# A change to a kernel

A Trainium2 kernel in raw Bass. Each change is traced through the code before it is run; then its result is given, and at the end why.

## The inputs

From the reference program:

~~~python
D_MODEL = 1024
BATCH = 1
SEQ = 256
DEPTH = 2
N_MIXERS = 2
N_HEADS = 8
HEAD_DIM = D_MODEL // N_HEADS
ATTN_WIDTH = N_HEADS * HEAD_DIM
BLOCK = 256
TOPK_BLOCKS = 3
QUERY_CHUNK = 32
CONV_WIDTH = 3
D_FF = int(math.ceil((8 * D_MODEL / 3) / 256) * 256)
N_ATTN_LAYERS = (DEPTH + 1) // 2
N_CONV_LAYERS = DEPTH // 2
EPS = 1e-6
N_A_LAYERS = DEPTH // 2
N_B_LAYERS = DEPTH - N_A_LAYERS
MIX_W = D_MODEL
MEM_LEN = 256
MEM_HEADS = 4
MEM_HEAD_DIM = 64
MEM_W = MEM_HEADS * MEM_HEAD_DIM
SEQ_MIX_W = MIX_W - MEM_W
HGRN_EXPAND = 128
HGRN_HEADS = SEQ_MIX_W // HGRN_EXPAND
HGRN_DK = HGRN_EXPAND
HGRN_DV = SEQ_MIX_W // HGRN_HEADS
HGRN_CHUNK = 64
SB_HEAD_DIM = 64
SB_HEADS = SEQ_MIX_W // SB_HEAD_DIM
SB_BLOCK = 128
A_IN_W = 4 * SEQ_MIX_W + MEM_W
B_IN_W = SEQ_MIX_W + MEM_W
N_GROUPS = 4
EXPERTS_PER_GROUP = 4
N_EXPERTS = N_GROUPS * EXPERTS_PER_GROUP
TOP_K_IN_GROUP = 2
D_EXPERT = 256
DEEPNORM_ALPHA = (2 * DEPTH) ** 0.25
DEEPNORM_BETA = (8 * DEPTH) ** -0.25
def setup_inputs(seed=0):
    out = dict(first_inputs(seed))
    for name, value in second_inputs(seed + 1).items():
        if name != "x":
            out[name + "_2"] = value
    return out
def setup_inputs(seed=0):
    import zlib
    import numpy as np
    out = dict(_drawn_inputs(seed))
    spreads = {}
    factors = {'norm_mix': 3.464,
     'norm_ffn': 4.515,
     'q_gain': 8.0,
     'k_gain': 8.0,
     'mem_2': 3.461,
     'a_gnorm_2': 8.0,
     'w_mem_kv_2': 2.999,
     'b_group_2': 8.0,
     'b_router_2': 8.0}
    for name, (base, spread) in spreads.items():
        noise = np.random.default_rng([zlib.crc32(name.encode()), seed]).standard_normal(out[name].shape)
        drawn = base * np.exp(spread * noise) if base else spread * noise
        out[name] = __import__('jax').numpy.asarray(drawn.astype(out[name].dtype))
    for name, factor in factors.items():
        out[name] = (out[name] * factor).astype(out[name].dtype)
    return out
~~~

## The kernel

This version passes the check below. Parts that the changes do not touch are left out, as marked.

~~~python
import math
from contextlib import ExitStack, contextmanager
import concourse.bass as bass
from concourse import mybir
F32 = mybir.dt.float32
F32R = mybir.dt.float32r
U8 = mybir.dt.uint8
I32 = mybir.dt.int32
ALU = mybir.AluOpType
ACT = mybir.ActivationFunctionType
AX = mybir.AxisListType
P = 128
S = 256
TT = S // P
D = 1024
KT = D // P
NC = 512
UK = 4
RAW = 6
SPL = 3
# ... lines 21 to 26 left out
GRP = 4
NTILE = NEXP + GRP
MIX = 768
HG = MIX // P
# ... lines 31 to 34 left out
class Count:
    def __init__(self, sem):
        self.sem, self.n, self.per, self.it = sem, 0, 0, None
    def value(self, ahead=0):
        return self.n + ahead if self.it is None else self.it * self.per + (self.n + ahead)
    def up(self, by=1):
        self.n += by
        return self.value()
# ... lines 43 to 52 left out
def narrow_units():
    out = {}
    for name, ws in (("a_in", (512, 512, 512, 512, 512, 512, 256)),):
        for i, w in enumerate(ws):
# ... lines 57 to 59 left out
def stream_plan():
# ... lines 61 to 64 left out
        plan[name] = at
        at += units
# ... lines 67 to 73 stand in the diff
    ctx = ExitStack()
    with ctx:
# ... lines 76 to 82 left out
        xs = sb("x_rows", [P, TT, D])
        hh = sb("h_high", [P, KT, S], F32R)
        hl = sb("h_low", [P, KT, S], F32R)
        FT = sb("features", [P, 20, S])
        features_at = nc.sbuf_base - 20 * S * 4
# ... lines 88 to 94 stand in the diff
        ident = sb("ident", [P, P])
        ones = sb("ones", [P, P])
# ... lines 97 to 107 left out
        rwr = sb("router_parts", [P, KT, 40], F32R)
        rwh, rwl = rwr[:, :, 0:20], rwr[:, :, 20:40]
# ... lines 110 to 122 left out
        lnv = W[:, 0:8 * 256].rearrange("p (g n) -> p g n", g=2)
        mstrict = W[:, 8 * 256:8 * 256 + 384]
# ... lines 125 to 131 stand in the diff
        sel_over = rt[:, 1536:1792].rearrange("p (t s) -> p t s", t=TT)
        sel_turned = tv[:, :, :].rearrange("p t d -> p (t d)")[:, 0:1280].rearrange("p (w t s) -> p w t s", w=GRP + 1, t=TT)
        slot_gate = rt[:, 384:384 + NTILE]
        group_hot = rt[:, 320:328].rearrange("p (t g) -> p t g", t=TT)
        in_windows = FT[:, :, :].rearrange("p (w a) t -> p w (a t)", a=4).rearrange("p w (k s) -> p w k s", s=P)
        ps = ctx.enter_context(nc.psum_tensor("ps", [P, 8, 512], F32))
# ... lines 138 to 198 left out
        router_ready = sem("router_ready")
        rw_high = sem("rw_high")
        rw_low = sem("rw_low")
        router_sums = sem("router_sums")
# ... lines 203 to 208 left out
        sel_ready = sem("sel_ready")
        rows_high = sem("rows_high")
        rows_low = sem("rows_low")
        gathered = sem("gathered")
        gather_taken = sem("gather_taken")
        window_high = sem("window_high")
        window_ready = sem("window_ready")
# ... lines 216 to 247 left out
        def moba_wave(w):
# ... lines 249 to 254 left out
            return dict(heads=heads, w=3 * P, spans=((0, P), (P, 3 * P)), turns=((0, 0), (P, P), (2 * P, 2 * P)),
                        blk=2 * w, nb=2, rows=P, turned=[W[:, o * 256:o * 256 + 1024].rearrange("p (a c) -> p a c", a=2) for o in (16, 20)])
        def mem_wave(l, w):
            heads = []
            for a in range(2):
                r = slice(64 * a, 64 * a + 64)
# ... lines 261 to 267 left out
            return dict(heads=heads, w=4 * P, spans=((0, S), (S, 2 * S)),
                        turns=((0, 0), (P, 2 * P), (2 * P, P), (3 * P, 3 * P)), blk=HG + w, nb=1, rows=64,
# ... lines 270 to 310 left out
            return x[:, 2 * a:2 * a + 2, :]
        def two_outs(a):
# ... lines 313 to 318 stand in the diff
        def _(sp):
# ... lines 320 to 338 left out
            def load(src_a, src_b, dst_a, dst_b, j=0):
                u = n[0] + j
                slot = u % RAW
                if u >= RAW or hsp.it is not None:
# ... lines 343 to 358 left out
            def gate_up(wg, wu, c0, j):
                g, u = (w.rearrange("(k p) n -> p k n", p=P) for w in (wg, wu))
                for q, k in enumerate((0, UK)):
# ... lines 362 to 385 left out
            def moe(layer):
                wg, wu = (A[name][layer].rearrange("e d f -> (e d) f") for name in ("w_gate_2", "w_up_2"))
                wd = A["w_down_2"][layer].rearrange("e f d -> (e f) d")
                def gu(e, j):
                    g, u = (w[bass.ds(e * D, D), :].rearrange("(k p) n -> p k n", p=P) for w in (wg, wu))
                    for q, k in enumerate((0, UK)):
# ... lines 392 to 460 left out
        def _(pool):
# ... lines 462 to 476 left out
            def gate_rows(layer):
                for g, c0 in enumerate((2 * D, 5 * D)):
                    pool.dma_start(gb[:, g, :], A["b_ada"][layer:layer + 1, c0:c0 + D].to_broadcast([P, D])) \
# ... lines 480 to 491 left out
            def ln_rows(kind, layer):
                pool.dma_start(lnv[:, 0, :], A[f"ln_{kind}_g_2"][layer:layer + 1, :].to_broadcast([P, D])) \
                    .then_inc(row_loaded, 16)
                pool.dma_start(lnv[:, 1, :], A[f"ln_{kind}_b_2"][layer:layer + 1, :].to_broadcast([P, D])) \
# ... lines 496 to 510 left out
            pst, lnd = Count(pool_step), Count(ln_applied)
            def apply_rows(turns):
# ... lines 513 to 519 stand in the diff
                    pool.wait_ge(pool_step, pst.up())
                    pool.tensor_tensor(xs[:, t, :], xs[:, t, :], lnv[:, 1, :], ALU.add).then_inc(ln_applied if t else pool_step, 1)
# ... lines 522 to 531 left out
        def _(act):
# ... lines 533 to 537 left out
            def split(j=0, waited=False):
                u = n[0] + j
                if u >= LIMIT:
                    return
                w = widths.get(u, NC)
                loaded = 32 * (u // RAW + 1)
                act.wait_ge(raw_loaded[u % RAW], loaded if hsp.it is None else hsp.it * 32 + loaded)
                if u >= SPL and not waited:
                    act.wait_ge(unit_used, used.up())
                act.activation(wh[u % SPL][:, :, 0:w], raw[u % RAW][:, :, 0:w], ACT.Copy).then_inc(h_split, 1)
                hsp.up()
            def ahead(upto):
                while n[0] < upto + SPL:
                    split()
# ... lines 552 to 557 left out
            def root_of(src, width, eps):
                act.activation(st[:, 2:4], src, ACT.Sqrt, bias=eps_col[eps], scale=1.0 / width).then_inc(root_ready, 1)
# ... lines 560 to 564 left out
            def ln_stats():
                root_table()
                act.wait_ge(stat_ready, stat.up())
                act.activation(st[:, 2:3], st[:, 57:58], ACT.Sqrt, bias=eps_col[LN_EPS]).then_inc(root_ready, 1)
                act.wait_ge(root_ready, rtr.up())
            def ln_rest(scale0=True):
                if scale0:
                    act.wait_ge(stat_ready, stat.up())
                    act.activation(xs[:, 0, :], xs[:, 0, :], ACT.Identity, bias=st[:, 6:7], scale=st[:, 4:5]).then_inc(scaled0, 1)
                    act.wait_ge(scaled0, sc0.up())
                act.wait_ge(stat_ready, stat.up())
                act.activation(st[:, 3:4], st[:, 59:60], ACT.Sqrt, bias=eps_col[LN_EPS]).then_inc(root_ready, 1)
                act.wait_ge(root_ready, rtr.up())
            def rms_stats(first=False):
# ... lines 579 to 584 left out
                root_of(st[:, 0:2], D, EPS)
            def bank_k(g):
                return ps[:, 4 + g, :].rearrange("p (k t) -> p k t", k=2)
            def transposed_mod(scale, shift, taken):
                if taken:
                    act.wait_ge(mod_taken, taken)
                for g in range(0, 4, 2):
                    act.wait_ge(xt_ready, xt.up(2))
                    for q in range(2):
                        k, b = 2 * g + 2 + q, ps[:, 5 + g, q * S:(q + 1) * S]
                        act.activation(b, b, ACT.Identity, bias=shift[:, k:k + 1], scale=scale[:, k:k + 1]).then_inc(act_step, 1)
                        act.wait_ge(act_step, step.up())
                    act.wait_ge(v_ready, v.up())
                    for j in (g, g + 1):
                        act.activation(hh[:, 2 * j:2 * j + 2, :], bank_k(j), ACT.Copy).then_inc(hh_ready, 1)
                        hhr.up()
            def transposed():
                for g in range(4):
                    act.wait_ge(xt_ready, xt.up())
                    act.activation(hh[:, 2 * g:2 * g + 2, :], bank_k(g), ACT.Copy).then_inc(hh_ready, 1)
# ... lines 605 to 607 left out
            act.activation(scol[:, :], cols[:, C_C:C_C + 8], ACT.Exp, scale=-1.0).then_inc(sc_ready, 1)
# ... lines 609 to 623 left out
            def qk_rs():
# ... lines 625 to 627 left out
                act.activation(rs, ps[:, 4:6, :].rearrange("p a b -> p (a b)"), ACT.Ln, bias=eps_col[EPS], scale=1.0 / P).then_inc(act_step, 1)
                act.wait_ge(act_step, step.up())
                act.activation(rs, rs, ACT.Exp, scale=-0.5).then_inc(rs_ready, 1)
# ... lines 631 to 638 left out
            def exps(waves, banks, w):
                act.wait_ge(nmax_ready, nmx.up())
                for a in range(2):
                    for t, (c0, c1) in enumerate(waves[w]["spans"]):
                        c = 4 * (w % 2) + 2 * a + t
                        i = act.activation(prob(w)[:, a, c0:c1], score_banks(w, banks)[:, a, c0:c1], ACT.Exp,
                                           bias=st[:, 8 + c:9 + c], accum_out=st[:, 16 + c:17 + c])
# ... lines 646 to 765 left out
            for g in range(2):
                act.activation(hh[:, 4 * g:4 * g + 4, :], Z[:, 1024 * g:1024 * g + 1024].rearrange("p (k t) -> p k t", k=4), ACT.Copy).then_inc(hh_ready, 1)
# ... lines 768 to 783 left out
            def features(b0, nb, func, last=True, skip=0, scale=1.0):
                src = pair().rearrange("p a (b t) -> p (a b) t", t=S)[:, skip:skip + nb, :]
                act.activation(FT[:, b0:b0 + nb, :], src, func, scale=scale).then_inc(lin_evac if last else act_step, 1)
# ... lines 787 to 825 left out
            act.activation(kd, kd, ACT.Ln, bias=1.0).then_inc(exp_ready, 1)
# ... lines 827 to 830 left out
            act.activation(FT[:, 6:12, :], sfx, ACT.Exp, bias=st[:, 64:65], scale=-1.0).then_inc(exp_ready, 1)
# ... lines 832 to 867 left out
            act.activation(hh[:, HG:HG + 2, :], FT[:, 18:20, :], ACT.Copy).then_inc(hh_ready, 1)
# ... lines 869 to 882 left out
            def root_logs(a):
                act.wait_ge(sq_sum, sqs.up())
                act.activation(two_heads(kd, a), ps[:, a, :].rearrange("p (b t) -> p b t", t=S), ACT.Ln, bias=eps_col[EPS],
                               scale=1.0 / P).then_inc(act_step, 1)
                act.wait_ge(act_step, step.up())
            def roots(a):
                act.activation(two_heads(kd, a), two_heads(kd, a), ACT.Exp, scale=-0.5).then_inc(rs_ready, 1)
                act.wait_ge(rs_ready, rsr.up())
            def outs_high(a):
                act.wait_ge(v_ready, v.up())
                act.activation(two_heads(hh, a), two_heads(sfx, a), ACT.Copy).then_inc(hh_ready, 1)
# ... lines 894 to 908 left out
            ln_stats()
# ... lines 910 to 922 stand in the diff
                    act.activation(rt[:, 64:104], rt[:, 64:104], ACT.Exp).then_inc(exp_ready, 1)
# ... lines 924 to 933 stand in the diff
                def window_in(w, ks=slice(0, KT)):
                    if w >= 2:
                        act.wait_ge(scattered, sct.up())
                    act.activation(window_h(hh, w)[:, ks, :], in_windows[:, w, ks, :], ACT.Copy).then_inc(window_high, 1)
# ... lines 938 to 953 left out
                def over_in():
                    act.wait_ge(over_gathered, ovg.up())
                    act.activation(in_windows[:, GRP, :, :].rearrange("p k s -> p (k s)"),
# ... lines 957 to 961 left out
                def y_part(h):
                    act.activation(window_h(hh, GRP)[:, 4 * h:4 * h + 4, :], ps[:, 2 + h, :].rearrange("p (k s) -> p k s", s=P),
                                   ACT.Copy).then_inc(y_high, 1)
                    yhi.up()
                def y_out(w):
                    act.wait_ge(unit_used, PLAN[ph] + 3 * (GRP * w + GRP - 1) + 5)
                    act.activation(window_h(hh, w), ps[:, 2:4, :].rearrange("p a (k s) -> p (a k) s", s=P), ACT.Copy).then_inc(y_high, 1)
                    yhi.up()
                ahead(PLAN[ph])
                sort_in()
# ... lines 972 to 982 stand in the diff
                    if e == 0:
                        y_out(w - 1)
                    if c < NTILE - 1:
                        split(2)
# ... lines 987 to 996 left out
                split(-1)
# ... lines 998 to 1016 left out
            def sb_exp(w):
                act.activation(sb_buf(w), sb_buf(w), ACT.Exp, scale=-1.0).then_inc(act_step, 1)
                act.wait_ge(act_step, step.up())
            def sb_log(w):
                act.activation(sb_buf(w), sb_buf(w), ACT.Ln, bias=1.0).then_inc(l_ready, 1)
# ... lines 1022 to 1027 left out
            features(18, 2, ACT.Copy, last=False, scale=64 ** -0.5)
# ... lines 1029 to 1041 left out
            features(0, 4, ACT.Copy, scale=64 ** -0.5)
# ... lines 1043 to 1048 left out
            features(4, 2, ACT.Copy, last=False, scale=64 ** -0.5)
# ... lines 1050 to 1060 left out
            for i in range(2, SBH // 2 + 3):
# ... lines 1062 to 1069 left out
                if i == 5:
                    act.activation(hh[:, HG:HG + 2, :], FT[:, 18:20, :], ACT.Copy).then_inc(hh_ready, 1)
# ... lines 1072 to 1084 left out
        def _(dve):
# ... lines 1086 to 1090 left out
            def split(j=0):
                u = n[0] + j
                if u >= LIMIT:
                    return
                w = widths.get(u, NC)
                dve.wait_ge(h_split, hsp.up())
                dve.tensor_tensor(wl[u % SPL][:, :, 0:w], raw[u % RAW][:, :, 0:w],
                                             wh[u % SPL][:, :, 0:w].bitcast(F32), ALU.subtract).then_inc(l_split, 1)
                lsp.up()
# ... lines 1100 to 1128 left out
            def ada(layer, c, acc, it=None, parts=(0, 1)):
                g = 12 * layer + c
                for q in parts:
                    dve.wait_ge(ada_loaded[q], 16 * (g - 3) if it is None else it * 32 + 16 * (g - 3))
# ... lines 1133 to 1172 left out
            def low(g):
                dve.wait_ge(hh_ready, hhr.up())
                dve.tensor_tensor(hl[:, 2 * g:2 * g + 2, :], bank_k(g),
                                            hh[:, 2 * g:2 * g + 2, :].bitcast(F32), ALU.subtract).then_inc(h_ready, 1)
                hr.up()
            def transposed_mod(scale, shift):
                for g in range(0, 4, 2):
                    dve.wait_ge(xt_ready, xt.up())
                    for q in range(2):
                        k = 2 * g + q
                        b = ps[:, 4 + g, q * S:(q + 1) * S]
                        dve.tensor_scalar(
                            b, b, scale[:, k:k + 1], shift[:, k:k + 1], ALU.mult, ALU.add).then_inc(v_ready if q else dve_step, 1)
# ... lines 1186 to 1223 left out
            def head_low(src, h, dst):
                dve.wait_ge(oh_ready, ohr.up())
                dve.tensor_tensor(dst, src, h.bitcast(F32), ALU.subtract).then_inc(ol_ready, 1)
# ... lines 1227 to 1317 left out
            def mem_rest(g):
                dve.wait_ge(mem_high, mhi.up())
                dve.tensor_tensor(mem_l[:, 2 * g:2 * g + 2, :], ps[:, 3, :].rearrange("p (k t) -> p k t", k=2),
                                  mem_h[:, 2 * g:2 * g + 2, :].bitcast(F32), ALU.subtract).then_inc(mem_low, 1)
            def ffn(ph, chunks, weight, extra=None, first_extra=None, tail=None):
# ... lines 1323 to 1330 left out
                def low_part():
                    dve.wait_ge(ah_ready, ahr.up())
                    dve.tensor_tensor(al[:, :, :], ps[:, 2, :].rearrange("p (k t) -> p k t", k=2),
                                                 ah[:, :, :].bitcast(F32), ALU.subtract).then_inc(a_split, 1)
# ... lines 1335 to 1410 left out
            for g in range(2):
                dve.wait_ge(hh_ready, hhr.up())
                dve.tensor_tensor(hl[:, 4 * g:4 * g + 4, :], Z[:, 1024 * g:1024 * g + 1024].rearrange("p (k t) -> p k t", k=4),
                                            hh[:, 4 * g:4 * g + 4, :].bitcast(F32), ALU.subtract).then_inc(h_ready, 1)
# ... lines 1415 to 1441 left out
            dve.scalar_tensor_tensor(pfx, f, 0.0, kd, ALU.min, ALU.subtract).then_inc(dve_step, 1)
# ... lines 1443 to 1489 left out
            dve.tensor_tensor(hl[:, HG:HG + 2, :], FT[:, 18:20, :], hh[:, HG:HG + 2, :].bitcast(F32), ALU.subtract).then_inc(ol_ready, 1)
# ... lines 1491 to 1504 left out
            def outs_low(a):
                dve.wait_ge(hh_ready, hhr.up())
                dve.tensor_tensor(two_heads(hl, a), two_heads(sfx, a), two_heads(hh, a).bitcast(F32), ALU.subtract).then_inc(ol_ready, 1)
# ... lines 1508 to 1516 left out
            def post_norm(after, last=False):
# ... lines 1518 to 1539 left out
                if last:
                    dve.wait_ge(row_loaded, 368)
                    for t in range(TT):
                        x = xs[:, t, :]
                        dve.scalar_tensor_tensor(x, x, st[:, 56 + 2 * t:57 + 2 * t], lnv[:, 0, :], ALU.subtract, ALU.mult).then_inc(dve_step, 1)
# ... lines 1545 to 1554 left out
                dve.tensor_scalar(xs[:, 1, :], xs[:, 1, :], st[:, 58:59], st[:, 5:6], ALU.subtract, ALU.mult).then_inc(x_ready, 1)
# ... lines 1556 to 1558 left out
            rin, rsum = Count(router_ready), Count(router_sums)
            rwc, rwlr = Count(rw_high), Count(rw_low)
            def router_low():
                dve.wait_ge(rw_high, rwc.up())
                dve.tensor_tensor(rwl, rw, rwh.bitcast(F32), ALU.subtract).then_inc(rw_low, 1)
                rwlr.up()
            grp, psr, sel, rhi, rlo = (Count(x) for x in (group_ready, pos_ready, sel_ready, rows_high, rows_low))
            whi, wrd, gtr, gsm = (Count(x) for x in (window_high, window_ready, gates_ready, gate_sums))
# ... lines 1567 to 1572 left out
            def sort_in():
                dve.wait_ge(router_sums, rsum.up())
# ... lines 1575 to 1588 left out
                done()
                dve.tensor_tensor(group_hot, score, top.unsqueeze(2).to_broadcast([P, TT, GRP]), ALU.is_equal).then_inc(group_ready, 1)
# ... lines 1591 to 1596 stand in the diff
                dve.scalar_tensor_tensor(place, by_tile(ps[:, 3, 80:88]), 1.0, group_hot, ALU.add, ALU.mult).then_inc(dve_step, 1)
                done()
                for t in range(TT):
# ... lines 1600 to 1608 stand in the diff
                dve.tensor_reduce(over, place, AX.X, ALU.max).then_inc(dve_step, 1)
                done()
# ... lines 1611 to 1669 left out
            def moe(ph):
                def window_in(w, ks=slice(0, KT)):
                    dve.wait_ge(window_high, whi.up())
                    dve.tensor_tensor(window_h(hl, w)[:, ks, :], in_windows[:, w, ks, :], window_h(hh, w)[:, ks, :].bitcast(F32),
                                      ALU.subtract).then_inc(window_ready, 1)
# ... lines 1675 to 1680 left out
                def low_part():
                    dve.wait_ge(ah_ready, ahr.up())
                    dve.tensor_tensor(al[:, :, 0:P], ps[:, 1, 0:S].rearrange("p (k s) -> p k s", k=2),
                                      ah[:, :, 0:P].bitcast(F32), ALU.subtract).then_inc(a_split, 1)
                    asp.up()
                def y_out(w):
                    dve.wait_ge(y_high, yhi.up())
                    dve.tensor_tensor(window_h(hl, w), ps[:, 2:4, :].rearrange("p a (k s) -> p (a k) s", s=P),
                                      window_h(hh, w).bitcast(F32), ALU.subtract).then_inc(y_low, 1)
# ... lines 1690 to 1693 left out
                window_in(0, slice(0, UK))
                gates()
                window_in(0, slice(UK, KT))
                ahead(PLAN[ph])
# ... lines 1698 to 1708 stand in the diff
                    if e == 0:
                        y_out(w - 1)
                    if c < NTILE - 1:
                        split(2)
# ... lines 1713 to 1716 left out
                split(-1)
                for h in range(2):
                    dve.wait_ge(y_high, yhi.up())
                    dve.tensor_tensor(window_h(hl, GRP)[:, 4 * h:4 * h + 4, :], ps[:, 2 + h, :].rearrange("p (k s) -> p k s", s=P),
                                      window_h(hh, GRP)[:, 4 * h:4 * h + 4, :].bitcast(F32), ALU.subtract).then_inc(y_low, 1)
# ... lines 1722 to 1757 left out
            for i in range(2, SBH // 2 + 3):
# ... lines 1759 to 1762 left out
                if i >= 3:
                    head_low(sb_out(i - 3), hh[:, i - 3, :], hl[:, i - 3, :])
                if i == 6:
                    dve.wait_ge(hh_ready, hhr.up())
                    dve.tensor_tensor(hl[:, HG:HG + 2, :], FT[:, 18:20, :], hh[:, HG:HG + 2, :].bitcast(F32), ALU.subtract).then_inc(ol_ready, 1)
# ... lines 1768 to 1776 left out
        def _(pe):
            lsp, used = Count(l_split), Count(unit_used)
            n = [0]
            def mm3(o, h1, l1, h2, l2, start, stop):
                pe.matmul(o, h1, h2, start=start, stop=False, skip_group_check=True)
                pe.matmul(o, h1, l2, start=False, stop=False, skip_group_check=True)
                return pe.matmul(o, l1, h2, start=False, stop=stop, skip_group_check=True)
            def unit_rows(u, bank, k0, w, first, last, rows0=False, fresh=()):
                pe.wait_ge(l_split, lsp.up())
                for t in range(TT):
                    for k in range(UK):
                        tok = slice(t * P, (t + 1) * P)
# ... lines 1789 to 1798 left out
            def bank_of_h(fresh, k):
                if fresh and k % 2 == 0:
                    pe.wait_ge(h_ready, hr.up())
# ... lines 1802 to 1847 left out
            def keep_busy(count, bank):
                for _ in range(count):
                    pe.matmul(ps[:, bank, 0:P], ones[:, :], ident[:, :], start=True, stop=True)
# ... lines 1851 to 1904 left out
            def scores(waves, banks, w):
                if w >= 2:
                    pe.wait_ge(e_ready, er.up())
                for a, m in enumerate(waves[w]["heads"]):
                    bank = score_banks(w, banks)[:, a, :]
                    for c0, c1, x, y in m["scores"]:
                        i = pe.matmul(bank[:, c0:c1], x, y, start=True, stop=not m["masked"], skip_group_check=True)
                        if m["masked"]:
                            i = pe.matmul(bank[:, c1 - P:c1], ident[:, :], mcausal[:, :], start=False, stop=True,
                                          skip_group_check=True)
                i.then_inc(s_ready, 1)
                sr.up()
            def heads(waves, banks, begun=0, after_scores=None):
                def turn(w):
                    pe.wait_ge(p_ready, pr.up())
                    if w:
                        pe.wait_ge(pt_evac, pte.value(1))
# ... lines 1922 to 1973 left out
            def mixed_chunk(pair, after_unit):
                pe.wait_ge(lin_evac, evac.up())
                for q in range(2):
                    pe.wait_ge(l_split, lsp.up())
                    unit_features(n[0], pair, 2, UK * q, q == 0, q == 1)
                    for t in range(TT):
                        for k in range(UK):
                            tok = slice(t * P, (t + 1) * P)
# ... lines 1982 to 1989 left out
            def half_rows(bank, k0, t, first, last):
                if t == 0:
                    pe.wait_ge(l_split, lsp.up())
                u, tok = n[0] % SPL, slice(t * P, (t + 1) * P)
# ... lines 1994 to 2043 left out
            def ffn(ph, chunks, fresh=True, before_last=None, with_mem=False):
                def gate_up(j, fresh=False):
                    for q in range(2):
                        pe.wait_ge(l_split, lsp.up())
                        u = n[0] + j + q
                        for t in range(TT):
                            for k in range(UK):
                                bank_of_h(fresh and t == 0, k)
                                tok = slice(t * P, (t + 1) * P)
# ... lines 2053 to 2064 left out
                def down(j, first, last):
# ... lines 2066 to 2068 left out
                    for t in range(TT):
                        for k in range(2):
                            tok = slice(t * P, (t + 1) * P)
# ... lines 2072 to 2143 left out
            for l in range(DEPTH):
# ... lines 2145 to 2149 left out
                for q in range(2):
                    pe.wait_ge(l_split, lsp.up())
                    unit_features(n[0], pair, 2, UK * q, q == 0, q == 1, x=(mem_h, mem_l))
                    for t in range(TT):
                        for k in range(UK):
                            tok = slice(t * P, (t + 1) * P)
# ... lines 2156 to 2171 left out
            def gate_block(i):
# ... lines 2173 to 2181 left out
                for k in range(UK):
                    j = mm3(o, wh[u][:, k, cs], wl[u][:, k, cs], hh[:, UK * q + k, :], hl[:, UK * q + k, :],
# ... lines 2184 to 2193 left out
            for l in range(9):
                for u in range(2):
# ... lines 2196 to 2202 left out
                    for j in range(3):
                        h = 3 * u + j
                        if l < 8:
                            for t in range(TT):
                                tok = slice(t * P, (t + 1) * P)
                                c = (j % 2) * S + t * P
                                i = pe.matmul(ps[:, o + j // 2, c:c + P], kk[:, h, tok], (qd if l else q)[:, h, tok], start=True, stop=True)
# ... lines 2210 to 2227 left out
            for h in range(HG):
# ... lines 2229 to 2232 left out
                pe.matmul(o[:, 0:P], v0, scD[:, h, 0:P], start=True, stop=True, skip_group_check=True)
                pe.matmul(o[:, P:S], v0, scX[:, h, :], start=True, stop=False, skip_group_check=True)
                i = pe.matmul(o[:, P:S], v1, scD[:, h, P:S], start=False, stop=True, skip_group_check=True)
# ... lines 2236 to 2241 left out
            keep_busy(4, 3)
# ... lines 2243 to 2245 left out
            def after_norm(count, fill):
                keep_busy(fill, 0)
                for t in range(TT):
                    if t:
                        pe.wait_ge(x_ready, count)
                    else:
                        pe.wait_ge(scaled0, sc0.up())
                    for g in range(4):
                        for k in range(2):
                            c = (2 * g + k) * P
                            i = pe.transpose(ps[:, 4 + g, k * S + t * P:k * S + (t + 1) * P], xs[:, t, c:c + P], ident[:, :])
# ... lines 2257 to 2270 stand in the diff
                rsum.up()
            rsum, rwlr = Count(router_sums), Count(rw_low)
            grp, psr, sel, rhi, rlo = (Count(x) for x in (group_ready, pos_ready, sel_ready, rows_high, rows_low))
            gth, gtk, wrd, gtr, gsm = (Count(x) for x in (gathered, gather_taken, window_ready, gates_ready, gate_sums))
            ovg, ovt, stn, ttk = Count(over_gathered), Count(over_taken), Count(sel_turns), Count(turns_taken)
            thi, ylo, sct, r1r = (Count(x) for x in (turn_high, y_low, scattered, row1_ready))
            def moe(applied):
                first_tri, all_ones = mstrict[:, 0:P], ones[:, :]
                def sort_in():
# ... lines 2280 to 2285 stand in the diff
                                     (84, ((all_ones, g0), (first_tri, g1)))):
                        for q, (m, g) in enumerate(terms):
                            i = pe.matmul(ps[:, 3, c:c + GRP], m, g, start=q == 0, stop=q == len(terms) - 1, skip_group_check=True)
                    i.then_inc(pos_ready, 1)
                    psr.up()
# ... lines 2291 to 2310 stand in the diff
                        for t in range(TT):
                            if w < GRP:
                                o, m, g = ps[:, 3, 96 + 4 * w:100 + 4 * w], sel_f[:, t, w, :], gate[:, t, 4 * w:4 * w + 4]
                            else:
                                o, m, g = ps[:, 3, 128:128 + NEXP], sel_over[:, t, :], gate[:, t, :]
                            i = pe.matmul(o, m, g, start=t == 0, stop=t == 1, skip_group_check=True)
# ... lines 2317 to 2322 stand in the diff
                            c = S * (w % 2) + P * t
                            i = pe.transpose(ps[:, (6, 6, 7, 7, 5)[w], c:c + P], m, ident[:, :])
                    i.then_inc(sel_turns, 1)
                    stn.up()
                def over_in():
                    pe.wait_ge(ln_applied, applied)
                    pe.wait_ge(turns_taken, ttk.up())
                    for k in range(KT):
                        for t in range(TT):
                            i = pe.matmul(ps[:, 4 + k // 4, (k % 4) * P:(k % 4 + 1) * P], xs[:, t, k * P:(k + 1) * P], sel_over[:, t, :],
                                          start=t == 0, stop=t == 1, skip_group_check=True)
                    i.then_inc(over_gathered, 1)
                    ovg.up()
                def gate_up(c):
                    w = c // GRP
                    for q in range(2):
                        if c % GRP == 0 and (q == 0 or c == 0):
                            pe.wait_ge(window_ready, wrd.up())
# ... lines 2341 to 2344 left out
                        for k in range(UK):
                            i = mm3(ps[:, 0, :], window_h(hh, w)[:, UK * q + k, :], window_h(hl, w)[:, UK * q + k, :],
# ... lines 2347 to 2374 left out
                def scatter(w):
# ... lines 2376 to 2378 left out
                    for h in range(2):
                        if w == GRP:
                            pe.wait_ge(y_low, ylo.up())
                        for t in range(TT):
                            for part in (hh, hl):
                                i = pe.matmul(ps[:, 4 + 2 * t + h, :], turn_r(w)[:, t, :], window_h(part, w)[:, 4 * h:4 * h + 4, :],
                                              start=w == 0 and part is hh, stop=w == GRP and part is hl, skip_group_check=True)
# ... lines 2386 to 2388 left out
                    i.then_inc(row1_ready if w == GRP else scattered, 1)
# ... lines 2390 to 2395 stand in the diff
                        gate_up(c + 1)
# ... lines 2397 to 2400 left out
                        over_in()
# ... lines 2402 to 2408 stand in the diff
            rr, spr, ar = Count(rest_ready), Count(sp_ready), Count(a_ready)
            lar = Count(la_ready)
            def sb_products(w):
# ... lines 2412 to 2417 left out
                for a in range(2):
                    r, bank = slice(64 * a, 64 * a + 64), sb_scores(w)[:, a, :]
                    q, k = FT[r, w, :], FT[r, 6 + w, :]
                    pe.matmul(bank[:, 0:S], k[:, 0:P], q[:, :], start=True, stop=False, skip_group_check=True)
                    j = pe.matmul(bank[:, S:S + P], k[:, P:S], q[:, P:S], start=False, stop=False, skip_group_check=True)
                j.then_inc(s_ready, 1)
                sr.up()
            def sb_rest(w):
                pe.wait_ge(sp_ready, spr.up())
                for a in range(2):
                    bank, nb = sb_scores(w)[:, a, :], sb_buf(w)[:, a, :]
                    pe.matmul(bank[:, 0:S], ntri[:, :], nb[:, 0:S], start=False, stop=False, skip_group_check=True)
                    pe.matmul(bank[:, P:S], nones, nb[:, S:S + P], start=False, stop=False, skip_group_check=True)
                    j = pe.matmul(bank[:, S:S + P], ntri[:, :], nb[:, S:S + P], start=False, stop=True, skip_group_check=True)
                j.then_inc(rest_ready, 1)
                rr.up()
            def sb_outs(w):
# ... lines 2435 to 2437 left out
                for a in range(2):
                    h, nb = 2 * w + a, sb_buf(w)[:, a, :]
                    o = sb_out(w)[64 * a:64 * a + 64, :]
                    pe.matmul(o, tv[:, 0, 64 * h:64 * h + 64], nb[:, 0:S], start=True, stop=False, skip_group_check=True)
                    j = pe.matmul(o[:, P:S], tv[:, 1, 64 * h:64 * h + 64], nb[:, S:S + P], start=False, stop=True,
                                  skip_group_check=True)
# ... lines 2444 to 2460 left out
            for i in range(2, SBH // 2 + 2):
# ... lines 2462 to 2465 left out
                if i == SBH // 2 + 1:
                    pe.wait_ge(ol_ready, olr.value(1))
                    half_rows(ps[:, 4, :], 0, 0, True, False)
                sb_outs(i - 2)
# ... lines 2470 to 2476 stand in the diff
        "w_kv_shared_2", "w_mem_kv_2", "w_o_2", "ln_mix_g_2", "ln_mix_b_2", "ln_ffn_g_2", "ln_ffn_b_2", "w_group_2",
        "b_group_2", "w_router_2", "b_router_2", "w_gate_2", "w_up_2", "w_down_2"]
def kernel(**inputs):
# ... lines 2480 to 2507 left out
    out = nc.dram_tensor("out_0", (1, S, D), _mybir.dt.float32, kind="ExternalOutput").ap()
# ... lines 2509 to 2511 left out
~~~

## The check

Each version is built for the chip and then run in the instruction-level simulator with its race detector on. The run must end, and the outputs must be finite and agree with the reference within bounds. A version can fail by a data race, a semaphore race, a deadlock, NaN or inf, wrong values, a read of memory that it has not written, or a refusal by the build. The simulator fills memory that was never written with NaN and refuses most reads of bytes that still belong to an earlier tile. The race detector takes semaphore waits and drains, with what follows from them, as order. Queue order serves between TensorE's matmuls and transposes, except in the row-tile case below; on another engine it does not order a compute instruction's write after an earlier compute instruction's read, whatever the distance. It also counts as data races, when nothing orders them, two engines on one PSUM bank and 32-partition quadrant, reads included; two matmuls from different row tiles of one tiling mode into one bank and quadrant; and two Pool instructions in which different Q7 cores both read or both write the same 16 partitions, the cores being counted from each operand's start partition. A wait on an engine's compute instruction covers its earlier compute instructions. Most reads of SBUF or PSUM bytes last written under another tensor's name are refused, padding included.

## Change 1, to the kernel above

~~~diff
--- before.py
+++ after.py
@@ -67,7 +67,6 @@
     plan["end"] = at
     return plan
 PLAN = stream_plan()
-GBANK = (0, 1, 4, 5, 6, 7, 4, 5)
 C_C, C_NMIX, C_NFFN, C_CONV, C_QG, C_KG, C_GN, C_BADA, C_LN = 0, 8, 24, 40, 64, 65, 66, 72, 168
 NCOL = 232
 def build(nc, A, out):
@@ -88,7 +87,12 @@
         mem_h, mem_l = (nc.alloc_sbuf_tensor_at(name, [P, KT, S], F32R, offset=features_at + i * KT * S * 4)
                         for i, name in enumerate(("mem_t_high", "mem_t_low")))
         tv = sb("rows", [P, TT, D])
+        rows_at = nc.sbuf_base - TT * D * 4
+        rows_hi = nc.alloc_sbuf_tensor_at("rows_high_part", [P, KT, S], F32R, offset=rows_at)
         W = sb("scratch", [P, 41 * 256])
+        scratch_at = nc.sbuf_base - 41 * 256 * 4
+        rows_lo = [nc.alloc_sbuf_tensor_at(f"rows_low_part{i}", [P, UK, S], F32R, offset=o)
+                   for i, o in enumerate((features_at + 16 * S * 4, scratch_at + 20 * 256 * 4))]
         Z = sb("small", [P, 8 * 256])
         ah = sb("act_high", [P, 2, S], F32R)
         al = sb("act_low", [P, 2, S], F32R)
@@ -125,7 +129,8 @@
         rw = W[:, 10 * 256:10 * 256 + 160].rearrange("p (k n) -> p k n", k=KT)
         rbias = W[:, 11 * 256:11 * 256 + 20]
         rt = W[:, 12 * 256:20 * 256]
-        rows_h, rows_l = (a[:, :, :].rearrange("p k (t s) -> p k t s", t=TT) for a in (hh, hl))
+        rows_h = rows_hi[:, :, :].rearrange("p k (t s) -> p k t s", t=TT)
+        rows_l = [a[:, :, :].rearrange("p k (t s) -> p k t s", t=TT) for a in rows_lo]
         x_parts = xs[:, :, :].rearrange("p t (k s) -> p k t s", s=P)
         sel_r = [a[:, :, :].rearrange("p a s -> p (a s)") for a in (ah, al)]
         sel_f = rt[:, 512:1536].rearrange("p (t w s) -> p t w s", t=TT, w=GRP)
@@ -313,6 +318,8 @@
             return ps[:, 4 + a, :].rearrange("p (b t) -> p b t", t=S)
         def half_heads(u):
             return slice(3 * u, 3 * u + 3)
+        def gather_bank(k):
+            return ps[:, 4 + k // 2, (k % 2) * S:(k % 2 + 1) * S]
         def level_bank(l, u):
             return 4 + 2 * u
         @block.sync
@@ -513,7 +520,7 @@
                 pool.wait_ge(x_ready, xrd.up())
                 pool.wait_ge(xt_ready, 4 * turns - 4)
                 if turns != 8:
-                    pool.wait_ge(window_ready, 2 if turns == 7 else GRP + 4)
+                    pool.wait_ge(sel_ready, 2 if turns == 7 else 4)
                 pool.wait_ge(row_loaded, ROWS[turns])
                 for t in range(TT):
                     pool.tensor_tensor(xs[:, t, :], xs[:, t, :], lnv[:, 0, :], ALU.mult).then_inc(pool_step, 1)
@@ -910,13 +917,17 @@
             ln_rest()
             act.wait_ge(x_ready, xrd.up())
             transposed_mod(*ln_cols(0, 0), 0)
-            sp_in, rsum, rhi = Count(router_ready), Count(router_sums), Count(rows_high)
+            sp_in, rhi = Count(router_ready), Count(rows_high)
             gth, gtk, whi = Count(gathered), Count(gather_taken), Count(window_high)
             ovg, ovt, stn, ttk = Count(over_gathered), Count(over_taken), Count(sel_turns), Count(turns_taken)
             thi, yhi, sct = Count(turn_high), Count(y_high), Count(scattered)
             def moe(ph, scale, shift):
+                def windows_out(w0, k):
+                    act.wait_ge(gathered, gth.up())
+                    act.activation(in_windows[:, w0:w0 + 2, k, :], gather_bank(k).rearrange("p (w s) -> p w s", w=2),
+                                   ACT.Identity, bias=shift[:, k:k + 1], scale=scale[:, k:k + 1]).then_inc(gather_taken, 1)
+                    gtk.up()
                 def sort_in():
-                    act.wait_ge(router_sums, rsum.up())
                     act.activation(rows_h, x_parts, ACT.Copy).then_inc(rows_high, 1)
                     rhi.up()
                     act.wait_ge(router_ready, sp_in.up())
@@ -924,10 +935,7 @@
                     act.wait_ge(exp_ready, exr.up())
                     act.preload_act_table_set("silu_and_others")
                     for k in range(KT):
-                        act.wait_ge(gathered, gth.up())
-                        act.activation(in_windows[:, 0:GRP, k, :], ps[:, GBANK[k], :].rearrange("p (w s) -> p w s", w=GRP),
-                                       ACT.Identity, bias=shift[:, k:k + 1], scale=scale[:, k:k + 1]).then_inc(gather_taken, 1)
-                        gtk.up()
+                        windows_out(0, k)
                         if k % UK == UK - 1:
                             act.wait_ge(gather_taken, gtk.value())
                             window_in(0, slice(k + 1 - UK, k + 1))
@@ -972,11 +980,14 @@
                 assert n[0] == PLAN[ph] + SPL
                 split()
                 silu()
-                split(1, True)
+                for k in range(KT):
+                    windows_out(2, k)
                 n[0] += 2
                 for c in range(1, NTILE):
                     w, e = divmod(c, GRP)
                     high()
+                    if c == 1:
+                        split(-1, True)
                     split()
                     silu()
                     split(1, True)
@@ -1591,6 +1602,11 @@
                 dve.wait_ge(group_ready, grp.up())
                 dve.tensor_tensor(g3(ex), g3(lg), mx.unsqueeze(2).to_broadcast([P, 10, 4]), ALU.subtract).then_inc(router_ready, 1)
                 dve.wait_ge(router_ready, rin.up())
+                dve.wait_ge(rows_high, rhi.up())
+                for i, x in enumerate(rows_l):
+                    ks = slice(UK * i, UK * i + UK)
+                    dve.tensor_tensor(x, x_parts[:, ks, :, :], rows_h[:, ks, :, :].bitcast(F32), ALU.subtract).then_inc(rows_low, 1)
+                    dve.wait_ge(rows_low, rlo.up())
                 place, over = by_tile(rt[:, 304:312]), rt[:, 312:314]
                 slots = ps[:, 2, 0:P]
                 dve.wait_ge(pos_ready, psr.up())
@@ -1600,9 +1616,6 @@
                     dve.tensor_tensor(sel_r[t].rearrange("p (w s) -> p w s", w=GRP), slots.unsqueeze(1).to_broadcast([P, GRP, P]),
                                       place[:, t, :].unsqueeze(2).to_broadcast([P, GRP, P]), ALU.is_equal).then_inc(sel_ready, 1)
                     dve.wait_ge(sel_ready, sel.up())
-                dve.wait_ge(rows_high, rhi.up())
-                dve.tensor_tensor(rows_l, x_parts, rows_h.bitcast(F32), ALU.subtract).then_inc(rows_low, 1)
-                dve.wait_ge(rows_low, rlo.up())
                 for t in range(TT):
                     dve.tensor_copy(sel_f[:, t, :, :].rearrange("p w s -> p (w s)"), sel_r[t].bitcast(F32)).then_inc(dve_step, 1)
                     done()
@@ -1698,11 +1711,12 @@
                 split()
                 gates_in()
                 product(0)
-                split(1)
                 n[0] += 2
                 for c in range(1, NTILE):
                     w, e = divmod(c, GRP)
                     low_part()
+                    if c == 1:
+                        split(-1)
                     split()
                     product(c)
                     split(1)
@@ -2257,14 +2271,16 @@
                         if t:
                             i.then_inc(xt_ready, 1)
                             xt.up()
+                    if t == 0:
+                        keep_busy(3, 0)
             def router():
-                keep_busy(8, 0)
+                keep_busy(11, 0)
                 pe.wait_ge(rw_low, rwlr.up())
-                for t in range(TT):
-                    tok = slice(t * P, (t + 1) * P)
-                    for k in range(KT):
-                        bank_of_h(t == 0, k)
-                        pe.matmul(ps[:, 3, 40 * t:40 * t + 40], hh[:, k, tok], rwr[:, k, :], start=k == 0, stop=False, skip_group_check=True)
+                for k in range(KT):
+                    bank_of_h(True, k)
+                    for t in range(TT):
+                        tok = slice(t * P, (t + 1) * P)
+                        pe.matmul(ps[:, 3, 40 * t:40 * t + 40], hh[:, k, tok], rwr[:, k, :], start=k == t == 0, stop=False, skip_group_check=True)
                         i = pe.matmul(ps[:, 3, 40 * t:40 * t + 20], hl[:, k, tok], rwh[:, k, :], start=False, stop=k == KT - 1,
                                       skip_group_check=True)
                 i.then_inc(router_sums, 1)
@@ -2280,6 +2296,7 @@
                     pe.wait_ge(row_loaded, 208)
                     pe.matmul(ps[:, 2, 0:P], all_ones, first_tri, start=True, stop=False, skip_group_check=True)
                     pe.matmul(ps[:, 2, 0:P], all_ones, ident[:, :], start=False, stop=True, skip_group_check=True)
+                    keep_busy(5, 0)
                     pe.wait_ge(group_ready, grp.up())
                     g0, g1 = group_hot[:, 0, :], group_hot[:, 1, :]
                     for c, terms in ((88, ((all_ones, g0), (all_ones, g1))), (80, ((first_tri, g0),)),
@@ -2291,20 +2308,26 @@
                     keep_busy(4, 0)
                     pe.wait_ge(sel_ready, sel.up(2))
                     pe.wait_ge(rows_high, rhi.up())
-                    for k0 in (0, 4):
-                        for part in (rows_h, rows_l):
-                            if part is rows_l and k0 == 0:
+                    for k0 in (0, UK):
+                        for low in (False, True):
+                            if low:
                                 pe.wait_ge(rows_low, rlo.up())
-                            for k in range(k0, k0 + 4):
-                                if part is rows_h and k >= 6:
-                                    pe.wait_ge(gather_taken, gtk.value(k - 3))
-                                for t in range(TT):
-                                    i = pe.matmul(ps[:, GBANK[k], :], part[:, k, t, :], sel_r[t],
-                                                  start=part is rows_h and t == 0, stop=part is rows_l and t == 1, skip_group_check=True)
-                                if part is rows_l:
-                                    i.then_inc(gathered, 1)
-                                    gth.up()
-                    gtk.up(8)
+                            for k in range(k0, k0 + UK):
+                                gather(k, 0, low)
+                def gather(k, w0, low):
+                    part = rows_l[k // UK][:, k % UK] if low else rows_h[:, k]
+                    for t in range(TT):
+                        i = pe.matmul(gather_bank(k), part[:, t, :], sel_r[t][:, w0 * P:(w0 + 2) * P],
+                                      start=not low and t == 0 and k % 2 == 0, stop=low and t == 1, skip_group_check=True)
+                    if low:
+                        i.then_inc(gathered, 1)
+                        gth.up()
+                def other_windows():
+                    pe.wait_ge(gather_taken, gtk.up(KT))
+                    for k in range(0, KT, 2):
+                        for low in (False, True):
+                            for j in range(2):
+                                gather(k + j, 2, low)
                 def gate_in():
                     pe.wait_ge(gates_ready, gtr.up())
                     for w in range(GRP + 1):
@@ -2317,6 +2340,7 @@
                     i.then_inc(gate_sums, 1)
                     gsm.up()
                 def sel_turn():
+                    pe.wait_ge(gather_taken, gtk.up(KT))
                     for w in range(GRP + 1):
                         for t in range(TT):
                             m = sel_f[:, t, w, :] if w < GRP else sel_over[:, t, :]
@@ -2390,6 +2414,7 @@
                     (r1r if w == GRP else sct).up()
                 sort_in()
                 gate_up(0)
+                other_windows()
                 for c in range(NTILE):
                     turn()
                     if c + 1 < NTILE:
@@ -2402,7 +2427,7 @@
                     if c and c % GRP == 0:
                         scatter(c // GRP - 1)
                 scatter(GRP)
-            after_norm(5, 10)
+            after_norm(5, 14)
             router()
             moe(1)
             after_norm(6, 18)
@@ -2470,7 +2495,7 @@
             half_rows(ps[:, 6, :], 0, 1, True, False)
             pe.wait_ge(ol_ready, olr.up(3))
             out_rows(begun=True)
-            after_norm(7, 10)
+            after_norm(7, 14)
             router()
             moe(3)
 _INS = ["x", "w_ada", "b_ada", "w_qkv", "w_o", "w_in", "w_out", "w_gate_up", "w_down", "mem_2", "a_w_in_2", "b_w_in_2",
~~~

### Trace

1. Hunks in order.
- `GBANK` (one bank per feature block, six banks) goes.
- `rows_hi` is placed over `tv`; `rows_lo[0]` over `FT` blocks 16 to 19; `rows_lo[1]` over `W` floats 5120 to 6143.
- `rows_h` and `rows_l` now view these instead of `hh` and `hl`.
- New `gather_bank(k)`: bank 4 + k//2, half k%2.
- Pool: the wait on `window_ready` becomes a wait on `sel_ready` (2 or 4).
- Act: `sort_in` loses its `router_sums` wait; new `windows_out(w0, k)`; windows 2 and 3 are evacuated after `silu()`; a split moves to c == 1.
- DVE: `rows_low` is raised twice, before `pos_ready`; a split moves likewise.
- PE: fillers into bank 0; the router loop becomes k-outer; `gather` and `other_windows` are new; `sel_turn` gains a `gather_taken` wait; fill counts change.

2. Do the aliases fit? `tv` holds 2 × 1024 = 2048 floats and `rows_hi` 8 × 256 = 2048, so it covers `tv` exactly. `rows_lo[0]` is 4 × 256 = 1024 floats at block 16 of `FT`, which ends at block 20. `rows_lo[1]` begins at 20·256, where `rt = W[:, 12 * 256:20 * 256]` ends. SBUF allocation does not grow.

3. Can a later tenant overwrite the aliases while PE still reads them?
- `sel_turned` lies in `tv` floats 0 to 1279 and is filled after `sel_turns`. `sel_turn` now opens with `pe.wait_ge(gather_taken, gtk.up(KT))`. `other_windows` took the count to 8 and this takes it to 16, so all gathers are evacuated first.
- Window 4 of `in_windows` is `FT` blocks 16 to 19. It is filled after `over_gathered`, and PE's `over_in` waits `turns_taken`, which follows `sel_turns`. That closes for `rows_lo[0]`.
- Other views of `W` at 20·256 and up during this phase may stand in left-out lines; no finding rests on them.

4. Are the alias bytes written under their own names before they are read? Act's `act.activation(rows_h, x_parts, ACT.Copy)` writes all of `rows_hi`. DVE's loop writes `rows_lo[0]` from k 0 to 3 and `rows_lo[1]` from k 4 to 7. PE waits `rhi.up()` and then one `rlo.up()` per low half, values 1 and 2, matching DVE's two increments. Closed.

5. May Act drop the `router_sums` wait? The old copy overwrote `hh`, which the router reads. The new copy writes `tv` and reads `xs`; half 0 is covered by `scaled0` and half 1 by `act.wait_ge(x_ready, xrd.up())`. The first write back into `hh` is `window_in(0, ...)`, after `gathered`, whose PE increment follows the router matmuls. Safe.

6. Does Pool now change `xs` too early? `apply_rows` multiplies `xs` in place. Readers are Act's `rows_h` copy and DVE's two subtractions. DVE waits `rows_high`, waits each `rows_low`, then raises `sel_ready` once per t. With two per mixture the thresholds 2 and 4 follow both reads. PE's transposes are still covered by `xt_ready`.

7. Router with `start=k == t == 0`: the t = 0, k = 0 matmul clears the bits of bank 3. Columns 40 to 79 then meet clear bits, so the t = 1, k = 0 matmul overwrites, and later ones add. The PSUM page of the Trainium skill allows this: `first_mm` on the first matmul only, with later groups in disjoint columns. `bank_of_h(True, k)` waits at even k, four times, as before. Values hold.

8. Gather flags: bank 4 takes k = 0 in columns 0 to 255 and k = 1 in 256 to 511. Only k even with t = 0 in the high pass starts. k = 1 finds clear bits, overwrites at t = 0 and adds at t = 1; the low passes add. Numbers are right in both `sort_in` and `other_windows`.

9. Who reads bank 4, and when? In `sort_in` the low pass runs `gather(0, 0, True)`: two matmuls into bank 4 columns 0 to 255, then `i.then_inc(gathered, 1)` brings the semaphore to 1. The next PE instructions are `gather(1, 0, True)`: two matmuls into bank 4 columns 256 to 511, then `gathered` = 2.

On Act, `windows_out(0, 0)` runs `act.wait_ge(gathered, gth.up())`, first value 1, then reads `gather_bank(0)`, bank 4 columns 0 to 255, on all 128 partitions.

Is there any order between Act's read of k = 0 and PE's low matmuls for k = 1? Act's wait at 1 covers PE only through k = 0's low matmuls. Act's other waits here are on DVE work (`router_ready`, `exp_ready`); the printed DVE chain to them does not depend on the gathers. In the other direction, PE waits on no `gather_taken` between the two gathers: the old wait `gtk.value(k - 3)` is gone, and the new ones stand in `other_windows` and `sel_turn`, both later. Nothing orders the two accesses.

10. Do disjoint columns save it? The skill's PSUM page says a TensorE write and a ScalarE read in the same bank and 32-partition quadrant collide even at disjoint columns, and the guard must be by bank and quadrant. All four quadrants are shared. The check counts this as a data race. The old code gave adjacent blocks separate banks, 0, 1, 4, 5, 6, 7, and waited for evacuation before it used 4 and 5 again.

11. The remaining trips. For k = 2 the wait is 3 and bank 5 is read while k = 3's low pass writes bank 5; for k = 6 the wait is 7 and bank 7 meets k = 7. An odd read, k = 1 at 2, has no later write to bank 4 until `other_windows`, which waits for 8 evacuations. In `other_windows` the low pass `gather(0, 2, True)` raises `gathered` to 9, and Act's `windows_out(2, 0)` at 9 reads bank 4 beside `gather(1, 2, True)`. The same fault repeats.

12. Deadlock: PE's `other_windows` needs 8 evacuations, which Act issues in `sort_in` after the first gathers. Act's second set needs `silu()`, which needs only `gate_up(0)`, issued before `other_windows`. The moved splits keep one issue each at c == 1. No cycle appears in the printed lines.

13. Fillers: `keep_busy` writes bank 0, where similar fillers already stood before the router; no printed reader uses bank 0 at these points.

14. Weighing: aliases, counts and flags close as far as printed. The paired gather banks do not: `gathered` is raised after each half bank, and Act reads that half while PE may still write the other. The missing order holds on every schedule, and it is met in the first mixture, before any output is compared. The forecast is a data race, a PSUM bank conflict between PE and Act on bank 4.

Verdict before the run: it fails with a data race (chance of passing: 4 in 100).

### Result

The version failed with a data race.

~~~text
PsumBankConflict: PSUM bank conflict (core 0): Activation READ(ps) and the earlier PE WRITE(ps) both use PSUM bank 4, partitions 0-31, and nothing orders them: the earlier instruction is PE instruction #4407 and engine Activation is only synchronized with PE instructions through #4405.
Prior Instruction I-9305 :  PE Matmult out=[dt.float32@ps_set+2304:[[4096, 128], [1, 256]]] in=[dt.float32r@act_low_set:[[512, 128], [1, 256]], dt.float32r@rows_low_part0_52_set+384:[[1024, 128], [1, 128]]] start_tensor_calc=False stop_tensor_calc=True tile_size=(128, 128) tile_position=(0, 0)  update:S[gathered]++1
Current Instruction I-2102 : ACT Activation wait:S[gathered]>=1 out=[dt.float32@features_set:[[5120, 128], [1024, 2], [1, 128]]] in=[dt.float32@ps_set+2048:[[4096, 128], [1, 256]], dt.float32@cols_set+184:[[232, 128], [1, 1]], dt.float32@cols_set+168:[[232, 128], [1, 1]], 0] func=ActivationFunctionType.Identity  update:S[gather_taken]++1
~~~

## Trying a fix

Steps 9 to 11 of the trace found this: Activation waits on `gathered` >= 1, synchronized through PE #4405, and reads bank 4, while PE #4407 writes +2304, columns 256 to 511, for k = 1. The repair must hold the even read until both halves are complete, in both passes; `windows_out` serves both.

~~~diff
--- before.py
+++ after.py
@@ -924,5 +924,6 @@
             def moe(ph, scale, shift):
                 def windows_out(w0, k):
-                    act.wait_ge(gathered, gth.up())
+                    if k % 2 == 0:
+                        act.wait_ge(gathered, gth.up(2))
                     act.activation(in_windows[:, w0:w0 + 2, k, :], gather_bank(k).rearrange("p (w s) -> p w s", w=2),
                                    ACT.Identity, bias=shift[:, k:k + 1], scale=scale[:, k:k + 1]).then_inc(gather_taken, 1)
~~~

Waits become 2, 4, 6, 8 and then 10 to 16 per mixture, so each bank is read only after its last low matmul. PE next writes it behind `gather_taken`. Counts still total 16, and PE finishes each pair without waiting on its evacuation, so no cycle arises. The last wait, 16, also precedes `high()`, which likely reuses `ah`. The remaining risk is a hidden conflict over the scratch alias in left-out lines, or one at the moved splits. Chance of passing: 80 in 100.

The patched version passed the check.

The run confirms that waiting for both halves leaves no conflict the check can find, here or in `other_windows`; the patched version was not run on a chip. The patch cures the fault and gives up evacuating an even half while PE fills its neighbour. "10 to 16 per mixture" holds for the first mixture only: `gth` is never reset, so the second waits for 18 to 32. That `high()` reuses `ah` was a guess at left-out lines. The "must" before the patch is too strong: PE could instead wait for the evacuation of the even half before its next matmul into that bank.

## Why change 1 failed

The deciding rule, in the check and the Trainium skill's PSUM page, is that two engines may not use one bank and quadrant unordered, disjoint columns included. Before the change `GBANK` kept neighbouring blocks apart and `gtk.value(k - 3)` guarded the reuse of banks 4 and 5. That page measured `PSUM_COLLISION` with wrong reads for such pairs, so a chip could report an error and read wrong values where the accesses overlap; this kernel was not run there.

The trace in hindsight. The forecast was right. Step 9 decided it, naming the exact pair, and step 10 supplied the bank-and-quadrant rule. The result confirms the missing order for k = 0 against k = 1. The repetitions in step 11, for k = 2, for k = 6 and in `other_windows`, follow from the same lines but were not reported.

One detail of step 9 is false: it counts `exp_ready` as DVE work, but the printed line `act.activation(rt[:, 64:104], rt[:, 64:104], ACT.Exp).then_inc(exp_ready, 1)` raises it on Act itself. That wait gives no order with PE's gathers either, so the verdict is untouched.

Steps 3 and 12 lean partly on left-out lines: the calls of `sel_turn` and the rest of `silu` and `gate_up`. Step 3 says so for the other views of `W`. The patched version keeps the aliases, the flags and the moved splits, so those doubts close for the check only.

To carry over. When a change packs two matmul outputs into the halves of one PSUM bank, check the order between each read of that bank by another engine and every matmul into it in the same 32-partition quadrants, whichever half it writes. Either the reader waits for the last matmul into the bank, or PE waits for the read of one half before it writes the other.
